# A change to a kernel

A Trainium2 kernel in raw Bass. Each change is traced through the code before it is run; then its result is given, and at the end why.

## The inputs

From the reference program:

~~~python
D_MODEL = 1024
BATCH = 1
SEQ = 512
DEPTH = 2
DEC_BATCH = 8
DEC_SEQ = 4
PAST_LEN = 2048
PAGE_SIZE = 128
N_A_LAYERS = DEPTH // 2
N_B_LAYERS = DEPTH - N_A_LAYERS
POOL_WINDOWS = (2, 4, 8, 16)
POOL_GROUPS = len(POOL_WINDOWS)
POOL_GROUP_DIM = D_MODEL // POOL_GROUPS
POOL_PAD = max(POOL_WINDOWS) - 1
DIL_PATTERNS = ((128, 1), (512, 4), (2048, 16))
N_DIL_GROUPS = len(DIL_PATTERNS)
HEAD_DIM = 64
HEADS_PER_GROUP = D_MODEL // 128
N_HEADS = N_DIL_GROUPS * HEADS_PER_GROUP
ATTN_GROUP_WIDTH = HEADS_PER_GROUP * HEAD_DIM
Q_WIDTH = N_DIL_GROUPS * ATTN_GROUP_WIDTH
KV_WIDTH = 2 * Q_WIDTH
N_BUCKETS = 32
MAX_DISTANCE = 2048
D_FF = ((8 * D_MODEL // 3 + 127) // 128) * 128
ALPHA = (2.0 * DEPTH) ** 0.25
BETA = (8.0 * DEPTH) ** -0.25
LN_EPS = 1e-5
Q_BLOCK = 128
NEG = -1e30
kernel_name = 'yoco_pool_dilated_macaron_deepnorm_step'
_drawn_inputs = setup_inputs
def setup_inputs(seed: int = 0) -> dict:
    key = jax.random.key(seed)
    ks = jax.random.split(key, 20)
    def nrm(k, shape, scale):
        return jax.random.normal(k, shape, jnp.float32) * scale
    x_prompt = nrm(ks[0], (BATCH, SEQ, D_MODEL), 1.0)
    x_sample = nrm(ks[1], (DEC_BATCH, DEC_SEQ, D_MODEL), 1.0)
    state_pool = nrm(ks[2], (N_A_LAYERS, DEC_BATCH, POOL_PAD, D_MODEL), 1.0)
    caches = [nrm(ks[3 + g], (DEC_BATCH, min(w, PAST_LEN), 2, HEADS_PER_GROUP, HEAD_DIM), 1.0)
              for g, (w, _) in enumerate(DIL_PATTERNS)]
    ln_g = 1.0 + nrm(ks[6], (DEPTH, 3, D_MODEL), 0.05)
    ln_b = nrm(ks[7], (DEPTH, 3, D_MODEL), 0.02)
    ffn_w13 = nrm(ks[8], (DEPTH, 2, D_MODEL, 2 * D_FF), D_MODEL ** -0.5)
    ffn_w2 = nrm(ks[9], (DEPTH, 2, D_FF, D_MODEL), (D_FF ** -0.5) * BETA)
    pool_w_in = nrm(ks[10], (N_A_LAYERS, D_MODEL, D_MODEL), D_MODEL ** -0.5)
    pool_w_grp = nrm(ks[11], (N_A_LAYERS, POOL_GROUPS, POOL_GROUP_DIM, POOL_GROUP_DIM), POOL_GROUP_DIM ** -0.5)
    pool_scale = 1.0 + nrm(ks[12], (N_A_LAYERS, D_MODEL), 0.1)
    pool_w_out = nrm(ks[13], (N_A_LAYERS, D_MODEL, D_MODEL), (D_MODEL ** -0.5) * BETA)
    kv_scale = jnp.array([1.0, BETA], jnp.float32)[None, None, :, None]
    attn_w_kv = (nrm(ks[14], (D_MODEL, N_DIL_GROUPS, 2, ATTN_GROUP_WIDTH), D_MODEL ** -0.5) * kv_scale).reshape(D_MODEL, KV_WIDTH)
    attn_w_q = nrm(ks[15], (N_B_LAYERS, D_MODEL, Q_WIDTH), D_MODEL ** -0.5)
    attn_w_o = nrm(ks[16], (N_B_LAYERS, ATTN_GROUP_WIDTH, D_MODEL), (ATTN_GROUP_WIDTH ** -0.5) * BETA)
    rel_bias = nrm(ks[17], (N_BUCKETS, N_HEADS), 0.3)
    return {'x_prompt': x_prompt, 'x_sample': x_sample, 'state_pool': state_pool,
            'cache_kv_w128': caches[0], 'cache_kv_w512': caches[1], 'cache_kv_w2048': caches[2],
            'ln_g': ln_g, 'ln_b': ln_b, 'ffn_w13': ffn_w13, 'ffn_w2': ffn_w2,
            'pool_w_in': pool_w_in, 'pool_w_grp': pool_w_grp, 'pool_scale': pool_scale, 'pool_w_out': pool_w_out,
            'attn_w_kv': attn_w_kv, 'attn_w_q': attn_w_q, 'attn_w_o': attn_w_o, 'rel_bias': rel_bias}
def setup_inputs(seed=0):
    import zlib
    import numpy as np
    out = dict(_drawn_inputs(seed))
    spreads = {}
    factors = {'cache_kv_w128': 3.27, 'cache_kv_w512': 3.046, 'cache_kv_w2048': 3.248, 'rel_bias': 6.792}
    for name, (base, spread) in spreads.items():
        noise = np.random.default_rng([zlib.crc32(name.encode()), seed]).standard_normal(out[name].shape)
        drawn = base * np.exp(spread * noise) if base else spread * noise
        out[name] = __import__('jax').numpy.asarray(drawn.astype(out[name].dtype))
    for name, factor in factors.items():
        out[name] = (out[name] * factor).astype(out[name].dtype)
    return out
~~~

## The kernel

This version passes the check below. Parts that the changes do not touch are left out, as marked.

~~~python
import math
from contextlib import ExitStack
import concourse.bass as bass
import numpy as np
from concourse import mybir
F32 = mybir.dt.float32
F32R = mybir.dt.float32r
ACT = mybir.ActivationFunctionType
ALU = mybir.AluOpType
AX_X = mybir.AxisListType.X
P = 128
D, SEQ, DEC_B, DEC_S = 1024, 512, 8, 4
SAMP = DEC_B * DEC_S
T = SEQ + SAMP
HALF = T // 2
DC = D // P
# ... lines 17 to 19 left out
PAD = 15
DH = 64
HEADS = 8
GW = HEADS * DH
GC = GW // P
NG = 3
DIL = (1, 4, 16)
# ... lines 27 to 32 stand in the diff
NEG = -1e30
RP = 384
SK = NG * (P + SAMP)
NCK = 9
BW = 16 + SAMP
PG, PB, PS = 0, 48, 96
NPAR = 104
STAGES = [("up0", 22, 8), ("down0", 8, 11), ("pin", 4, 8), ("pgrp", 1, 8), ("pout", 4, 8),
# ... lines 41 to 44 left out
RES = ("down0", "pout", "down1", "down2", "wo", "down3")
UNITS = {n: u for n, u, _ in STAGES}
KT = {n: k for n, _, k in STAGES}
# ... lines 48 to 58 left out
def shape_constants():
    table = np.zeros((NBUCKET + 1, NG, RP), np.float32)
    for x in range(RP):
        for g in range(NG):
# ... lines 63 to 65 left out
            else:
                d = 127 - x
                step = DIL[g] // DIL[1]
# ... lines 69 to 93 left out
class Steps:
    def __init__(self, sem):
        self.sem, self.n, self.i, self.start = sem, 0, None, 0
    def add(self, instruction, k=1):
        instruction.then_inc(self.sem, k)
        self.n += k
    def value(self):
        if self.i is None:
            return self.n
        return self.start + self.per * self.i + (self.n - self.start)
# ... lines 104 to 108 left out
def build(nc, A, O):
    ctx = ExitStack()
    names = [0]
    def sb(where, name, shape, dt=F32):
        return where.enter_context(nc.sbuf_tensor("t_" + name, shape, dt))
    def sem(name):
        return ctx.enter_context(nc.semaphore(name))
    with ctx:
# ... lines 117 to 123 left out
        ident = sb(ctx, "ident", [P, P])
        invd = sb(ctx, "inv_d", [P, P])
        par = sb(ctx, "params", [P, NPAR])
        eps = sb(ctx, "eps", [P, 1])
# ... lines 128 to 132 left out
        elem = sb(ctx, "elementwise", [P, 3 * T])
        sg, hf, sq = (elem[:, j * T:(j + 1) * T] for j in range(3))
        tab = sb(ctx, "bias_rows", [HEADS, NG, RP])
        s_bias = sb(ctx, "samp_bias", [P, NG * (P + BW)])
        s_sc = sb(rq, "samp_scores", [P, NG, 256])
        q_lo = sb(rq, "q_rows_lo", [SAMP, 2 * GW], F32R)
# ... lines 139 to 145 stand in the diff
        s_stat = work[:, 1920:1928]
        s_nk = work[0:SAMP, 1928:1928 + NG * 256]
        p_key = elem[:, 0:NG * 256]
        p_nk = elem[0:SAMP, NG * 256:2 * NG * 256]
        hist = sb(ctx, "history", [P, DC, DEC_B * PAD])
        inv = sb(ctx, "inv_count", [P, 4, 16])
        rx = ExitStack()
        xhi = sb(rx, "x_hi", [P, DC, T], F32R)
        xlo = sb(rx, "x_lo", [P, DC, T], F32R)
# ... lines 155 to 159 left out
        ptok = sb(rh, "par_tok", [NPAR, P])
# ... lines 161 to 188 left out
        ot = sb(hq, "o_feat", [P, GC, T])
# ... lines 190 to 196 left out
        ohi = sb(rh, "o_hi", [P, GC, T], F32R)
        olo = sb(rh, "o_lo", [P, GC, T], F32R)
        rh.close()
        ytok = sb(rh, "y_tok", [P, QB + 1, D])
# ... lines 201 to 215 left out
        ps = [ctx.enter_context(nc.psum_tensor(f"pair{j}", [P, 2, 512], F32)) for j in range(4)]
        pa, pb, pc, pd = ps
        def halves(t):
            return t[:, :, 0:HALF]
        def split(t):
            return t.rearrange("p (a n) -> p a n", a=2)
# ... lines 222 to 228 left out
        w_used = [sem(f"w_used{s}") for s in range(2)]
        consts_in = sem("consts_in")
        xtok_in = sem("xtok_in")
        ptok_in = sem("ptok_in")
        consts_made = sem("consts_made")
        par_t = sem("par_transposed")
        par_ok = sem("par_ready")
        in_t = sem("in_transposed")
        in_evac = sem("in_evacuated")
        x_ready = sem("x_parts_ready")
        act_step = sem("act_step")
        dve_step = sem("dve_step")
        pool_step = sem("pool_step")
        res_made = sem("residual_made")
        sq_made = sem("squares_made")
        acc_made = sem("sums_made")
# ... lines 245 to 253 stand in the diff
        gate_silu = sem("gate_silu")
        h_made = sem("hidden_made")
        h_hi_made = sem("hidden_hi_made")
        h_lo_made = sem("hidden_lo_made")
# ... lines 258 to 328 left out
        o_ready = sem("o_ready")
        ohi_ok = sem("ohi_ok")
        y_t = sem("y_t")
        y_ok = [sem(f"y_ok{s}") for s in range(2)]
        y_out = sem("y_out")
        b0_in = [sem(f"b0_in{h}") for h in range(2)]
        done = sem("outputs_done")
# ... lines 336 to 354 left out
        def _(sp):
# ... lines 356 to 371 left out
            def stream(stage, i):
                for s in range(2):
                    if not (stage == "up0" and first_turn(i)):
                        sp.wait_ge(lo_made[s], FIRST[stage] + i)
                    sp.dma_start(raw[s][:, 0:KT[stage], :], unit_source(stage, s, i)).then_inc(raw_in[s], 16)
            def stream_all(stage, start=0):
                with sp.Fori(start, UNITS[stage]) as i:
# ... lines 379 to 384 stand in the diff
            for stage in ("down0", "pin", "pgrp", "pout", "up1", "down1"):
                stream_all(stage)
            stream("up2", 0)
            stream("up2", 1)
            sp.wait_ge(x_ready, 4 * DC)
            for n, part in enumerate((xhi, xlo)):
# ... lines 391 to 394 left out
            sp.wait_ge(res_made, DC * RES.index("down2") + DC)
# ... lines 396 to 399 left out
            def kt_store(i, s):
                g, j = i // 4, i % 4
                if j < 2:
                    sp.wait_ge(kv_evac[s], i + 1)
                    sp.dma_start(kt_d.ap()[g * GC + 2 * j + s], kvt[s][:, 0:SEQ]).then_inc(kt_out[s], 16)
            def kv_store(i, s):
                g, col = i // 4, ((i % 4) * 2 + s) * P
                sp.wait_ge(kv_tok[s], 2 * i + 2)
                if g == 0:
                    sp.dma_start(kv0_d.ap().rearrange("(j p) n -> p j n", p=P)[:, :, col:col + P],
                                 kvp[s][:]).then_inc(kv_out[s], 16)
                    sp.dma_start(O["kv_p0"].rearrange("b w k h d -> (b w) (k h d)")[:, col:col + P],
                                 kvp[s][:, QB - 1, :]).then_inc(kv_out[s], 16)
# ... lines 413 to 417 left out
            def bias0(r, h, first=False):
                if not first:
                    sp.wait_ge(s_ok, HEADS * (r - 1) + 4 * h + 4)
# ... lines 421 to 443 left out
            for s in range(2):
                sp.wait_ge(w_used[s], FIRST["wo"])
# ... lines 446 to 465 left out
            out_p = O["y_p"].rearrange("b (j p) d -> p (b j) d", p=P)
            for j in range(QB):
                sp.wait_ge(y_ok[0], j + 1)
                sp.wait_ge(y_ok[1], j + 1)
                sp.dma_start(out_p[:, j, :], ytok[:, j, :]).then_inc(y_out, 16)
            sp.wait_ge(y_ok[0], QB + 1)
# ... lines 472 to 478 stand in the diff
                sp.wait_ge(kv_out[s], 32 * UNITS["kv"])
                sp.wait_ge(kt_out[s], 16 * UNITS["kv"] // 2)
            sp.wait_ge(kvn_out, 16 * NG)
        @block.tensor
        def _(pe):
            def products(out, s, kt, hi, lo, first=True, last=True, each=None, at=0):
                for k in range(kt):
                    if each:
                        each(k)
                    for n, (w, a) in enumerate(((whi[s], hi), (whi[s], lo), (wlo[s], hi))):
                        for j in range(2):
                            m = nc.tensor.matmul(out[:, j, 0:HALF], w[:, at + k, :], a(k)[:, j * HALF:(j + 1) * HALF],
                                                 start=first and k == 0 and n == 0,
                                                 stop=last and k == kt - 1 and n == 2)
                return m
# ... lines 494 to 497 left out
            def first_units(stage, count):
                for s in range(2):
                    pe.wait_ge(lo_made[s], FIRST[stage] + 1)
                for k in range(DC):
                    pe.wait_ge(x_ready, count - DC + k + 1)
                    for s in range(2):
                        for n, (w, a) in enumerate(((whi[s], xhi), (whi[s], xlo), (wlo[s], xhi))):
                            for j in range(2):
                                m = nc.tensor.matmul(ps[s][:, j, 0:HALF], w[:, k, :],
                                                     a[:, k, j * HALF:(j + 1) * HALF],
                                                     start=k == 0 and n == 0, stop=k == DC - 1 and n == 2)
# ... lines 509 to 516 stand in the diff
                    pe.wait_ge(in_evac, c - 1)
                for j in range(QB):
# ... lines 519 to 524 stand in the diff
                    pe.wait_ge(lo_made[0], base + i + 1)
                    pe.wait_ge(gate_silu, FC * f + i)
                    products(pa, 0, DC, stream_x, stream_xl).then_inc(w_used[0], 1)
                    pe.wait_ge(lo_made[1], base + i + 1)
                    pe.wait_ge(h_made, FC * f + i)
                    products(pb, 1, DC, stream_x, stream_xl).then_inc(w_used[1], 1)
# ... lines 531 to 533 left out
            def down(stage):
                f, base = int(stage[4]), FIRST[stage]
                def chunk(i, out, first=False):
                    for s in range(2):
# ... lines 538 to 540 left out
                        elif s == 0:
                            pe.wait_ge(res_made, DC * RES.index(stage) + i - 1)
                        products(out, s, KH, lambda k: hhi[:, KH * s + k, :], lambda k: hlo[:, KH * s + k, :],
                                 first=s == 0, last=s == 1).then_inc(w_used[s], 1)
                chunk(0, pa, True)
                chunk(1, pb, True)
# ... lines 547 to 560 stand in the diff
                    turn(0, True)
                with pe.Fori(1, UNITS[stage]) as i:
# ... lines 563 to 580 stand in the diff
                m = nc.tensor.transpose(pd[:, c // 4, (c % 4) * n:(c % 4 + 1) * n], sttok[:, c * P:(c + 1) * P],
                                        ident[0:n, 0:n])
            m.then_inc(st_t, 1)
            pe.wait_ge(tab_in, 64)
            pe.wait_ge(rb_copied, 4)
            pe.wait_ge(par_ok, 1)
            pe.wait_ge(in_evac, DC)
# ... lines 588 to 598 left out
            pe.wait_ge(in_evac, DC)
            ready = DC
# ... lines 601 to 604 left out
            linear("pin", stream_x, stream_xl, lambda s, i: pe.wait_ge(u_evac, 2 * i - 1 + s), ready)
# ... lines 606 to 609 left out
            for g in range(4):
                for s in range(2):
# ... lines 612 to 617 left out
                    m.then_inc(w_used[s] if g == 3 else z_done, 1)
            pe.wait_ge(z_ready, DC)
            linear("pout", lambda k: zhi[:, k, :], lambda k: zlo[:, k, :],
                   lambda s, i: pe.wait_ge(res_made, DC * RES.index("pout") + 2 * i - 1 + s))
# ... lines 622 to 631 left out
            linear("q", stream_x, stream_xl, lambda s, i: pe.wait_ge(q_evac, 2 * i - 1 + s), ready)
            def kv_units(s, i, first=False, each=None):
# ... lines 634 to 636 left out
                products(ps[s], s, DC, lambda k: yhi[:, k, :], lambda k: ylo[:, k, :], each=each) \
                    .then_inc(w_used[s], 1)
# ... lines 639 to 653 left out
            def key_scores(b, s):
                pe.wait_ge(qb_ok, b + 1)
                pe.wait_ge(kc_ok, b + 1)
                for c in range(GC):
                    at = HALF + c * 2 * DEC_S
                    m = nc.tensor.matmul(pa[:, 1, at:at + 2 * DEC_S], k_t[:, c * P:(c + 1) * P], q_b[s][:, c, :],
                                         start=False, stop=False,
                                         skip_group_check=True)
# ... lines 662 to 726 left out
            for k in range(2):
                for g in range(NG):
                    at = NG * P + g * SAMP
# ... lines 730 to 733 left out
            for g in range(NG):
                for k in range(2):
                    at = (g % 2) * 256 + k * P
# ... lines 737 to 743 left out
            for c in range(GC):
                for g in range(NG):
                    at = g * 2 * GW + GW + c * P
# ... lines 747 to 771 left out
            def scores(r, h, first):
                c, lo = h // 2, DH * (h % 2)
# ... lines 774 to 793 left out
            def turn_probs(r, h, first):
                pe.wait_ge(p_ok, HEADS * r + h + 1)
                if not (first and h < 2):
                    pe.wait_ge(pt_ok, HEADS * r + h - 1)
# ... lines 798 to 800 left out
            def values(r, h, first):
                pe.wait_ge(pt_ok, HEADS * r + h + 1)
# ... lines 803 to 806 left out
                for g in (1, 2):
                    nc.tensor.matmul(out, pt[:, (g + 1) * P:(g + 2) * P], v_p[g][:, r, cols], start=g == 1, stop=False,
                                     skip_group_check=True)
# ... lines 810 to 817 left out
            def tile(r, first, last):
                lag = 2 if first else 0
                for h in range(HEADS):
                    turn_probs(r, h, first)
                    if h + 2 < HEADS:
                        scores(r, h + 2, first)
                    elif not last:
                        scores(r + 1, h + 2 - HEADS, False)
                    if first and h == 0:
                        pe.wait_ge(v_in, 16 * NG)
                    if lag <= h < lag + 6:
                        n = h - lag
                        sample_values(r, n // 3, range(n % 3 * 3, n % 3 * 3 + 3))
                    values(r, h, first)
                sample_outputs(r)
                pe.wait_ge(on_ok, r + 1)
                if not first:
                    pe.wait_ge(ot_ok, r)
                for c in range(GC):
                    m = nc.tensor.transpose(pc[:, 1, c * P:(c + 1) * P], o_n[:, c * P:(c + 1) * P], ident[:])
                m.then_inc(on_t, 1)
            pe.wait_ge(kt_in, 32)
            pe.wait_ge(snv_ok, 1)
            scores(0, 0, True)
            scores(0, 1, True)
            tile(0, True, False)
# ... lines 844 to 867 stand in the diff
            def round_hi(stage, s, i):
                if stage is None:
                    return
                u = FIRST[stage] + i
                act.wait_ge(raw_in[s], 16 * (u + 1))
                if not (stage == "up0" and first_turn(i)):
                    act.wait_ge(w_used[s], u)
                nc.scalar.activation(whi[s][:, 0:KT[stage], :], raw[s][:, 0:KT[stage], :], ACT.Copy) \
                    .then_inc(hi_made[s], 1)
            def turns(n, stage, body):
                body(0, stage, 1)
# ... lines 879 to 894 stand in the diff
            act.wait_ge(sb_mm, 1)
            nc.scalar.activation(s_bias[:, 0:NG * P], pc[:, 0, 0:NG * P], ACT.Copy).then_inc(sb_evac, 1)
            act.wait_ge(st_t, 1)
            nc.scalar.activation(hist[:].rearrange("p (a c) n -> p a (c n)", a=2), pd[:, :, 0:4 * DEC_B * PAD],
                                 ACT.Copy).then_inc(st_evac, 1)
            def up(stage):
                f, base = int(stage[2]), FIRST[stage]
                def turn(i, nxt, j):
                    if first_turn(i):
                        round_hi(nxt, 0, j)
                    act.wait_ge(w_used[0], base + i + 1)
                    if not first_turn(i):
                        act.wait_ge(h_made, FC * f + i)
                    nc.scalar.activation(split(sg[:]), halves(pa), ACT.Silu).then_inc(gate_silu, 1)
# ... lines 909 to 912 left out
                    nc.scalar.activation(hhi[:, i, :], hf[:], ACT.Copy).then_inc(h_hi_made, 1)
                turns(FC, stage, turn)
            def square(stage, c, i):
                act.wait_ge(res_made, DC * RES.index(stage) + i + 1)
                if not first_turn(i):
                    act.wait_ge(acc_made, ACCS * RES.index(stage) + 2 * i)
                nc.scalar.activation(sq[:], x[:, c, :], ACT.Square).then_inc(sq_made, 1)
            def root_table():
                nc.scalar.activation(root[:], eps[:], ACT.Sqrt)
            def down(stage):
                def turn(i, nxt, j):
                    round_hi(nxt, 0, j)
                    round_hi(nxt, 1, j)
                    square(stage, i, i)
# ... lines 927 to 937 stand in the diff
                                  scale=par[:, PG + k * DC + c:PG + k * DC + c + 1])
                    if stage != "down3":
                        nc.scalar.activation(xhi[:, c, :], x[:, c, :], ACT.Identity, **affine)
                    nc.scalar.activation(x[:, c, :], x[:, c, :], ACT.Identity, **affine).then_inc(ln_x, 1)
                if (AFTER[stage] or "")[:2] == "up":
                    nc.scalar.activation(root[:], eps[:], ACT.Silu)
# ... lines 944 to 946 left out
            def pin(i, nxt, j):
                for s in range(2):
                    c = 2 * i + s
                    round_hi(nxt, s, j)
                    act.wait_ge(w_used[s], FIRST["pin"] + i + 1)
# ... lines 952 to 971 left out
            for c in range(DC):
# ... lines 973 to 975 left out
                else:
                    act.wait_ge(w_used[s], FIRST["pgrp"] + 1)
# ... lines 978 to 981 left out
                act.wait_ge(act_step, step.value())
                nc.scalar.activation(zhi[:, c, :], zf[:], ACT.Copy).then_inc(z_scaled, 1)
# ... lines 984 to 1009 left out
            def kv_chunk(s, i, stored, nxt, j, first=False, keys=None, b=None):
# ... lines 1011 to 1018 left out
                nc.scalar.activation(split(kvt[s][:]), halves(ps[s]), ACT.Copy).then_inc(kv_evac[s], 1)
# ... lines 1020 to 1035 left out
            nc.scalar.activation(q_hi[:], pc[0:SAMP].rearrange("p a n -> p (a n)"), ACT.Copy).then_inc(qhi_ok, 1)
# ... lines 1037 to 1054 left out
            nc.scalar.activation(s_nk[:, 0:512], pb[0:SAMP, 0, :], ACT.Copy).then_inc(snk_ok, 1)
            nc.scalar.activation(s_nk[:, 512:768], pb[0:SAMP, 1, 0:256], ACT.Copy).then_inc(snk_ok, 1)
# ... lines 1057 to 1061 left out
            for dst, src in ((p_key, pb[:]), (p_nk, pa[0:SAMP])):
                nc.scalar.activation(dst[:, 0:512], src[:, 0, :], ACT.Copy).then_inc(pkey_ok, 1)
                nc.scalar.activation(dst[:, 512:768], src[:, 1, 0:256], ACT.Copy).then_inc(pkey_ok, 1)
            def exps(r, h, first):
                act.wait_ge(s_ok, HEADS * r + h + 1)
                if not (first and h < 2):
                    act.wait_ge(pt_done, HEADS * r + h - 1)
                nc.scalar.activation(p_p[h % 2][:], s_p[h % 2][:], ACT.Exp, bias=a_stat[:, 1, r, h:h + 1],
                                     accum_out=a_stat[:, 2, r, h:h + 1]).then_inc(p_ok, 1)
            def turned(r, h, first):
                act.wait_ge(pt_done, HEADS * r + h + 1)
                if not (first and h < 2):
                    act.wait_ge(pv_done, HEADS * r + h - 1)
                nc.scalar.activation(pt_p[h % 2][:], pb[:, h % 2, :], ACT.Copy).then_inc(pt_ok, 1)
# ... lines 1076 to 1081 stand in the diff
                act.wait_ge(on_t, r + 1)
                tokens = ot[:, :, 0:SEQ].rearrange("p c (q r) -> p c q r", r=QB)
# ... lines 1084 to 1096 stand in the diff
            down("down3")
            norm("down3", 5)
# ... lines 1099 to 1105 stand in the diff
            def round_lo(stage, s, i):
                if stage is None:
                    return
                k = KT[stage]
                dve.wait_ge(hi_made[s], FIRST[stage] + i + 1)
                nc.vector.tensor_tensor(wlo[s][:, 0:k, :], raw[s][:, 0:k, :], whi[s][:, 0:k, :].bitcast(F32),
                                        ALU.subtract).then_inc(lo_made[s], 1)
            def turns(n, stage, body):
                body(0, stage, 1)
                with dve.Fori(1, n - 1) as i:
                    body(i, stage, i + 1)
                body(n - 1, AFTER[stage], 0)
            nc.vector.memset(invd[:], 1.0 / D).then_inc(consts_made, 1)
# ... lines 1119 to 1124 stand in the diff
            dve.wait_ge(rb_copied, 2)
            n = NBUCKET + 1
            def heads(g):
                return rbx[:, g * HEADS:(g + 1) * HEADS].rearrange("k (c h) -> k c h", c=GC).unsqueeze(1) \
                    .to_broadcast([n, 4, GC, 2])
            for v in range(6):
                for i in range(DEC_S) if v >= DEC_S else (v,):
                    m = nc.vector.tensor_copy(
# ... lines 1133 to 1142 stand in the diff
                f, base = int(stage[2]), FIRST[stage]
                def turn(i, nxt, j):
                    round_lo(nxt, 0, j)
                    dve.wait_ge(w_used[1], base + i + 1)
# ... lines 1147 to 1149 left out
                    nc.vector.tensor_tensor(split(hf[:]), split(sg[:]), halves(pb), ALU.mult).then_inc(h_made, 1)
# ... lines 1151 to 1155 left out
            def residual(stage, out, c, scale, s, used):
                dve.wait_ge(w_used[s], used)
                nc.vector.scalar_tensor_tensor(out=split(x[:, c, :]), in0=halves(out), scalar=scale,
                                               in1=split(x[:, c, :]), op0=ALU.mult, op1=ALU.add) \
                    .then_inc(res_made, 1)
            def down(stage):
                base = FIRST[stage]
                def pair(i, last):
                    for h in range(2):
                        nxt, j = (AFTER[stage], 0) if last and h else (stage, i + h + 1)
                        round_lo(nxt, 0, j)
                        residual(stage, ps[h], i + h, 0.5 / ALPHA, 1, base + i + h + 1)
                        round_lo(nxt, 1, j)
                with dve.Fori(0, DC - 2, 2) as i:
# ... lines 1170 to 1188 stand in the diff
                    low(stage, DC - 1)
            def low(stage, c):
                dve.wait_ge(ln_x, DC * RES.index(stage) + c + 1)
                nc.vector.tensor_tensor(xlo[:, c, :], x[:, c, :], xhi[:, c, :].bitcast(F32), ALU.subtract) \
                    .then_inc(x_ready, 1)
            up("up0")
# ... lines 1195 to 1198 left out
            def pin(i, nxt, j):
                for s in range(2):
# ... lines 1201 to 1210 left out
                    dve.wait_ge(dve_step, step.value())
                    dve.wait_ge(u_evac, c + 1)
                    src, w = e, 1
                    for level in range(g + 1):
# ... lines 1215 to 1219 left out
                        dve.wait_ge(dve_step, step.value())
# ... lines 1221 to 1226 left out
                    dve.wait_ge(dve_step, step.value())
# ... lines 1228 to 1230 left out
                    dve.wait_ge(dve_step, step.value())
                    step.add(nc.vector.tensor_copy(phi[:, c, :], diff[:, 0:T]))
                    dve.wait_ge(dve_step, step.value())
# ... lines 1234 to 1319 left out
            dve.wait_ge(dve_step, step.value())
            step.add(nc.vector.reduce_max(s_stat[:, 0:2], s_row, axis=AX_X))
            dve.wait_ge(dve_step, step.value())
            nc.vector.tensor_scalar(s_stat[:, 2:4], s_stat[:, 0:2], -1.0, None, ALU.mult).then_inc(smax_ok, 1)
            dve.wait_ge(sexp_ok, 2)
            step.add(nc.vector.reciprocal(s_stat[:, 6:8], s_stat[:, 4:6]))
            dve.wait_ge(dve_step, step.value())
# ... lines 1327 to 1347 left out
            def sample_values(r):
# ... lines 1349 to 1351 left out
                nc.vector.tensor_copy(o_s, pd[0:64, 0, :]).then_inc(sv_evac, 1)
# ... lines 1353 to 1360 left out
            def head(r, h):
                dve.wait_ge(s_done, HEADS * r + h + 1)
                dve.wait_ge(b0_in[h // 4], 64 * (r + 1))
                b = h % 2
                if not (first_turn(r) and h < 2):
                    dve.wait_ge(p_ok, HEADS * r + h - 1)
                nc.vector.tensor_tensor(s_p[b][:, 0:256], pa[:, b, 0:256], b0[:, h, :], ALU.add)
                step.add(nc.vector.tensor_tensor(s_p[b][:, 256:512], pa[:, b, 256:512], b12[:, h, :], ALU.add))
                dve.wait_ge(dve_step, step.value())
                step.add(nc.vector.reduce_max(a_stat[:, 0, r, h:h + 1], s_p[b][:], axis=AX_X))
                dve.wait_ge(dve_step, step.value())
                nc.vector.tensor_scalar(a_stat[:, 1, r, h:h + 1], a_stat[:, 0, r, h:h + 1], -1.0, None, ALU.mult) \
                    .then_inc(s_ok, 1)
            def tile(r, last):
                for h in range(HEADS):
# ... lines 1376 to 1381 stand in the diff
                sample_values(r)
                dve.wait_ge(pv_done, HEADS * (r + 1))
                if not first_turn(r):
                    dve.wait_ge(on_t, r)
                nc.vector.tensor_tensor(o_n[:].rearrange("p (h d) -> p h d", d=DH),
                                        pc[:, 0, :].rearrange("p (h d) -> p h d", d=DH),
                                        a_stat[:, 3, r, :].unsqueeze(2).to_broadcast([P, HEADS, DH]), ALU.mult) \
                    .then_inc(on_ok, 1)
                sample_outputs(r)
            dve.wait_ge(kvn_out, 16 * NG)
            dve.wait_ge(b12_in, 32)
            tile(0, False)
            with dve.Fori(1, QB - 1) as r:
                step.turn(r - 1, 2 * HEADS + 1)
# ... lines 1396 to 1405 stand in the diff
            down("down3")
            norm("down3", last=True)
# ... lines 1408 to 1414 stand in the diff
                nc.gpsimd.memset(accs[:], 0.0).then_inc(acc_zero, 1)
                nc.gpsimd.memset(accq[:], 0.0).then_inc(acc_zero, 1)
                pool.wait_ge(acc_zero, 2 * RES.index(stage) + 2)
                base = RES.index(stage)
                def add(c):
                    if not first_turn(c):
                        pool.wait_ge(acc_made, ACCS * base + 2 * c)
                    pool.wait_ge(res_made, DC * base + c + 1)
                    nc.gpsimd.tensor_tensor(accs[:], accs[:], x[:, c, :], ALU.add).then_inc(acc_made, 1)
                    pool.wait_ge(sq_made, DC * base + c + 1)
                    nc.gpsimd.tensor_tensor(accq[:], accq[:], sq[:], ALU.add).then_inc(acc_made, 1)
                add(0)
                with pool.Fori(1, DC - 1) as c:
# ... lines 1428 to 1434 stand in the diff
            centre("down0")
            pool.wait_ge(utok_ok, 1)
            pool.dma_start(O["pool_p"][0, 0, :, :], utok[0:PAD, :]).then_inc(utok_out, 16)
            pool.dma_start(O["pool_s"][0, :, PAD - DEC_S:PAD, :], utok[PAD:PAD + SAMP, :]).then_inc(utok_out, 16)
# ... lines 1439 to 1447 left out
            def load(b, first, rest, kv, into):
                pool.dma_start(first, c0[b, :, kv, :]).then_inc(into, 16)
                pool.dma_start(rest[:, 0:4, :], c1[b, :, :, kv, :]).then_inc(into, 16)
                pool.dma_start(rest[:, 4:8, :], c2[b, :, 0:DEC_S, kv, :]).then_inc(into, 16)
# ... lines 1452 to 1455 left out
            def queries(b, s):
                nc.gpsimd.tensor_copy(sel[s][:], ident[0:SAMP, bass.ds(DEC_S * b, DEC_S)].unsqueeze(2)
                                      .to_broadcast([SAMP, DEC_S, P]))
                nc.gpsimd.tensor_copy(q_b[s][:], q_bd[:, 0:GC, bass.ds(2 * DEC_S * b, 2 * DEC_S)]).then_inc(qb_ok, 1)
            for s in range(2):
                pool.wait_ge(w_used[s], FIRST["kv"])
# ... lines 1462 to 1466 left out
            for h in range(2):
                part = slice(DH * h, DH * h + DH)
                nc.gpsimd.tensor_copy(q_bd[part].rearrange("p c (t h) -> p c t h", h=2)[:, :, :, h],
                                      qt[part, :, SEQ:T]).then_inc(qbd_ok, 1)
# ... lines 1471 to 1478 left out
            for s in range(2):
                pool.wait_ge(w_used[s], FIRST["wo"])
# ... lines 1481 to 1484 left out
            def probs(b, s):
# ... lines 1486 to 1488 left out
                tiles = p_b[s][:, 1:, :].rearrange("p (g i) n -> p g i n", g=2)
# ... lines 1490 to 1500 left out
            probs(1, 1)
            with pool.Fori(1, DEC_B // 2) as n:
                for s in range(2):
# ... lines 1504 to 1510 stand in the diff
            centre("down3")
OUTPUTS = [("y_p", (1, SEQ, D)), ("y_s", (DEC_B, DEC_S, D)), ("pool_p", (1, 1, PAD, D)), ("pool_s", (1, DEC_B, PAD, D)),
           ("kv_p0", (1, 128, 2, HEADS, DH)), ("kv_p1", (1, SEQ, 2, HEADS, DH)), ("kv_p2", (1, SEQ, 2, HEADS, DH)),
           ("kv_s0", (DEC_B, DEC_S, 2, HEADS, DH)), ("kv_s1", (DEC_B, DEC_S, 2, HEADS, DH)),
           ("kv_s2", (DEC_B, DEC_S, 2, HEADS, DH))]
def kernel(**inputs):
# ... lines 1517 to 1519 left out
    arrays, A, O = {}, {}, {}
    for name, a in {**inputs, **shape_constants()}.items():
        a = np.ascontiguousarray(a)
        arrays["in_" + name] = a
        A[name] = nc.dram_tensor("in_" + name, a.shape, mybir.dt.from_np(a.dtype), kind="ExternalInput").ap()
    for name, shape in OUTPUTS:
        O[name] = nc.dram_tensor("out_" + name, shape, F32, kind="ExternalOutput").ap()
# ... lines 1527 to 1529 left out
~~~

## The check

Each version is built for the chip and then run in the instruction-level simulator with its race detector on. The run must end, and the outputs must be finite and agree with the reference within bounds. A version can fail by a data race, a semaphore race, a deadlock, NaN or inf, wrong values, a read of memory that it has not written, or a refusal by the build. The simulator fills memory that was never written with NaN and refuses most reads of bytes that still belong to an earlier tile.

## Change 1, to the kernel above

~~~diff
--- before.py
+++ after.py
@@ -27,6 +27,8 @@
 WIN = (128, 512, 2048)
 NKEY = 129
 NBUCKET, MAXDIST = 32, 2048
+LN_TILES = [(0, 0, P), (P, P, P), (HALF - P, 2 * P, HALF - 2 * P),
+            (HALF, HALF, P), (HALF + P, HALF + P, P), (T - P, HALF + 2 * P, HALF - 2 * P)]
 QB = SEQ // P
 ALPHA = (2.0 * 2) ** 0.25
 LN_EPS = 1e-5 / ALPHA ** 2
@@ -139,7 +141,8 @@
         sel += [sb(rq, "one_hot1", [SAMP, DEC_S, P], F32R)]
         rq.close()
         work = sb(ctx, "work", [P, 5 * T])
-        accs, accq, mean, var, rstd = (work[:, j * T:(j + 1) * T] for j in range(5))
+        accs, accq, mean = (work[:, j * T:(j + 1) * T] for j in range(3))
+        ln_tok = sb(ctx, "norm_tokens", [P, 4, len(LN_TILES)])
         s_row = work[:, 768:768 + 2 * SK].rearrange("p (k n) -> p k n", k=2)
         p_b = [work[:, n * NCK * 32:(n + 1) * NCK * 32].rearrange("p (t n) -> p t n", t=NCK) for n in range(2)]
         o_s = work[0:2 * 32, 768:768 + GW]
@@ -245,9 +248,11 @@
         acc_zero = sem("sums_zero")
         stats = sem("norm_sums")
         ln_mean = sem("norm_mean")
-        ln_sq = sem("norm_mean_squared")
         ln_var = sem("norm_var")
         ln_std = sem("norm_std")
+        ln_inv = sem("norm_inverse_std")
+        ln_spread = sem("norm_spread")
+        ln_m = sem("norm_mean_spread")
         ln_sub = sem("norm_centred")
         ln_t = sem("norm_scaled")
         ln_x = sem("norm_out")
@@ -379,6 +384,7 @@
                     stream(stage, i)
             stream("up0", 0)
             stream_all("up0", 1)
+            sp.dma_start(O["pool_s"][0, :, 0:PAD - DEC_S, :], A["state_pool"][0, :, DEC_S:PAD, :]).then_inc(done, 16)
             sp.wait_ge(tab_evac, NG)
             for g in range(NG):
                 sp.dma_start(tab_d.ap()[g], tab[:, g, :].unsqueeze(1).to_broadcast([HEADS, P, RP])).then_inc(tab_out, 16)
@@ -472,7 +478,6 @@
             sp.wait_ge(y_ok[1], QB + 1)
             sp.dma_start(O["y_s"].rearrange("b t d -> (b t) d"), ytok[0:SAMP, QB, :]).then_inc(y_out, 16)
             sp.wait_ge(y_out, 16 * (QB + 1))
-            sp.dma_start(O["pool_s"][0, :, 0:PAD - DEC_S, :], A["state_pool"][0, :, DEC_S:PAD, :]).then_inc(done, 16)
             sp.wait_ge(done, 16)
             sp.wait_ge(utok_out, 32)
             for s in range(2):
@@ -509,8 +514,6 @@
                         if k == DC - 1:
                             m.then_inc(w_used[s], 1)
             pe.wait_ge(consts_in, 32)
-            pe.wait_ge(ptok_in, 48)
-            nc.tensor.transpose(pc[:, 0, 0:NPAR], ptok[:], ident[0:NPAR, 0:NPAR]).then_inc(par_t, 1)
             pe.wait_ge(xtok_in, 32)
             for c in range(DC):
                 if c >= 2:
@@ -519,6 +522,8 @@
                     nc.tensor.transpose(ps[c % 2][:, 0, j * P:(j + 1) * P], xtok[:, j, c * P:(c + 1) * P], ident[:])
                 nc.tensor.transpose(ps[c % 2][:, 1, 0:SAMP], xtok[0:SAMP, 4, c * P:(c + 1) * P],
                                     ident[0:SAMP, 0:SAMP]).then_inc(in_t, 1)
+            pe.wait_ge(ptok_in, 48)
+            nc.tensor.transpose(pc[:, 0, 0:NPAR], ptok[:], ident[0:NPAR, 0:NPAR]).then_inc(par_t, 1)
             def up(stage, ready):
                 f, base = int(stage[2]), FIRST[stage]
                 def turn(i):
@@ -547,14 +552,15 @@
                 with pe.Fori(2, DC, 2) as i:
                     chunk(i, pa)
                     chunk(i + 1, pb)
-            def linear(stage, hi, lo, evac, ready=None):
+            def linear(stage, hi, lo, evac, ready=None, each=None):
                 base = FIRST[stage]
                 def turn(i, first):
                     for s in range(2):
                         pe.wait_ge(lo_made[s], base + i + 1)
                         if not first:
                             evac(s, i)
-                        products(ps[s], s, KT[stage], hi, lo).then_inc(w_used[s], 1)
+                        products(ps[s], s, KT[stage], hi, lo, each=each if first and s == 0 else None) \
+                            .then_inc(w_used[s], 1)
                 if ready:
                     first_units(stage, ready)
                 else:
@@ -563,18 +569,28 @@
                     turn(i, False)
             def norm(stage):
                 n = RES.index(stage)
-                def add(out, a, first):
-                    for j in range(2):
-                        m = nc.tensor.matmul(out[:, j, 0:HALF], invd[:], a[:, j * HALF:(j + 1) * HALF],
-                                             start=first, stop=not first)
+                def add(bank, a, first):
+                    for i, (t0, _, _) in enumerate(LN_TILES):
+                        m = nc.tensor.matmul(pa[:, bank, i:i + 1], a[:, t0:t0 + P], invd[:, 0:1],
+                                             start=first and i == 0, stop=False, skip_group_check=True)
+                    return m
+                def spread(out, k):
+                    for i, (t0, at, size) in enumerate(LN_TILES):
+                        m = nc.tensor.matmul(out[:, at // HALF, at % HALF:at % HALF + size],
+                                             ln_tok[:, k, i:i + 1].to_broadcast([P, P]),
+                                             ident[:, at - t0:at - t0 + size], start=True, stop=True)
                     return m
                 pe.wait_ge(acc_made, ACCS * (n + 1))
-                add(pc, accs, True)
-                add(pd, accq, True)
+                add(0, accs, True)
+                add(1, accq, True)
                 pe.wait_ge(res_made, DC * (n + 1))
-                add(pc, x[:, DC - 1, :], False).then_inc(stats, 1)
+                add(0, x[:, DC - 1, :], False).then_inc(stats, 1)
                 pe.wait_ge(sq_made, DC * (n + 1))
-                add(pd, sq, False).then_inc(stats, 1)
+                add(1, sq, False).then_inc(stats, 1)
+                pe.wait_ge(ln_mean, n + 1)
+                spread(pc, 0).then_inc(ln_spread, 1)
+                pe.wait_ge(ln_inv, n + 1)
+                spread(pd, 3).then_inc(ln_spread, 1)
             pe.wait_ge(st_in, 16)
             for c in range(DC):
                 n = DEC_B * PAD
@@ -844,24 +860,26 @@
             with pe.Fori(1, QB - 1) as r:
                 tile(r, False, False)
             tile(QB - 1, False, True)
-            pe.wait_ge(o_ready, 1)
             linear("wo", lambda k: ohi[:, k, :], lambda k: olo[:, k, :],
-                   lambda s, i: pe.wait_ge(res_made, DC * RES.index("wo") + 2 * i - 1 + s))
+                   lambda s, i: pe.wait_ge(res_made, DC * RES.index("wo") + 2 * i - 1 + s),
+                   each=lambda k: pe.wait_ge(o_ready, k + 1))
             norm("wo")
             ready += DC
             up("up3", ready)
             down("down3")
             norm("down3")
-            pe.wait_ge(ln_x, DC * RES.index("down3") + DC)
-            for j in range(QB + 1):
-                if j >= 2:
-                    pe.wait_ge(y_ok[0], j - 1)
-                    pe.wait_ge(y_ok[1], j - 1)
-                n, t0 = (P, j * P) if j < QB else (SAMP, SEQ)
-                for c in range(DC):
-                    m = nc.tensor.transpose(ps[j % 2][0:n, c // 4, (c % 4) * P:(c % 4 + 1) * P], x[:, c, t0:t0 + n],
+            for c in range(DC):
+                pe.wait_ge(ln_x, DC * RES.index("down3") + c + 1)
+                for j in range(QB):
+                    m = nc.tensor.transpose(ps[j][:, c // 4, (c % 4) * P:(c % 4 + 1) * P], x[:, c, j * P:(j + 1) * P],
                                             ident[:])
-                m.then_inc(y_t, 1)
+                    if c == DC - 1:
+                        m.then_inc(y_t, 1)
+            for s in range(2):
+                pe.wait_ge(y_ok[s], 1)
+            for c in range(DC):
+                m = nc.tensor.transpose(pa[0:SAMP, c // 4, (c % 4) * P:(c % 4 + 1) * P], x[:, c, SEQ:T], ident[:])
+            m.then_inc(y_t, 1)
         @block.scalar
         def _(act):
             step = Steps(act_step)
@@ -879,16 +897,17 @@
                 with act.Fori(1, n - 1) as i:
                     body(i, stage, i + 1)
                 body(n - 1, AFTER[stage], 0)
-            round_hi("up0", 0, 0)
-            round_hi("up0", 1, 0)
-            act.wait_ge(par_t, 1)
-            nc.scalar.activation(par[:], pc[:, 0, 0:NPAR], ACT.Copy).then_inc(par_ok, 1)
             for c in range(DC):
+                if c == 4:
+                    round_hi("up0", 0, 0)
+                    round_hi("up0", 1, 0)
                 act.wait_ge(in_t, c + 1)
                 nc.scalar.activation(x[:, c, 0:SEQ], ps[c % 2][:, 0, :], ACT.Copy)
                 step.add(nc.scalar.activation(x[:, c, SEQ:T], ps[c % 2][:, 1, 0:SAMP], ACT.Copy))
                 act.wait_ge(act_step, step.value())
                 nc.scalar.activation(xhi[:, c, :], x[:, c, :], ACT.Copy).then_inc(in_evac, 1)
+            act.wait_ge(par_t, 1)
+            nc.scalar.activation(par[:], pc[:, 0, 0:NPAR], ACT.Copy).then_inc(par_ok, 1)
             act.wait_ge(tab_mm, 1)
             for g, src in enumerate((pa[:, 0, :], pa[:, 1, :], pb[:, 0, :])):
                 nc.scalar.activation(tab[:, g, :], src[0:HEADS, 0:RP], ACT.Copy).then_inc(tab_evac, 1)
@@ -927,11 +946,10 @@
                 root_table()
                 turns(DC, stage, turn)
             def norm(stage, k):
-                act.wait_ge(stats, 2 * RES.index(stage) + 1)
-                nc.scalar.activation(split(var[:]), halves(pc), ACT.Square).then_inc(ln_sq, 1)
-                nc.scalar.activation(split(mean[:]), halves(pc), ACT.Copy).then_inc(ln_mean, 1)
                 act.wait_ge(ln_var, RES.index(stage) + 1)
-                nc.scalar.activation(rstd[:], var[:], ACT.Sqrt, bias=eps[:, 0:1]).then_inc(ln_std, 1)
+                nc.scalar.activation(ln_tok[:, 2, :], ln_tok[:, 1, :], ACT.Sqrt, bias=eps[:, 0:1]).then_inc(ln_std, 1)
+                act.wait_ge(ln_spread, 2 * RES.index(stage) + 1)
+                nc.scalar.activation(split(mean[:]), halves(pc), ACT.Copy).then_inc(ln_m, 1)
                 for c in range(DC):
                     act.wait_ge(ln_t, DC * RES.index(stage) + c + 1)
                     affine = dict(bias=par[:, PB + k * DC + c:PB + k * DC + c + 1],
@@ -1076,6 +1094,9 @@
             def tile(r, first):
                 exps(r, 0, first)
                 for h in range(HEADS):
+                    if isinstance(r, int) and r == QB - 1 and h == HEADS - 1:
+                        round_hi("wo", 0, 0)
+                        round_hi("wo", 1, 0)
                     if h + 1 < HEADS:
                         exps(r, h + 1, first)
                     turned(r, h, first)
@@ -1084,13 +1105,13 @@
                 nc.scalar.activation(tokens[:, :, :, r], pc[:, 1, :].rearrange("p (c q) -> p c q", c=GC), ACT.Copy) \
                     .then_inc(ot_ok, 1)
             tile(0, True)
-            with act.Fori(1, QB) as r:
+            with act.Fori(1, QB - 1) as r:
                 tile(r, False)
-            round_hi("wo", 0, 0)
-            round_hi("wo", 1, 0)
+            tile(QB - 1, False)
             act.wait_ge(ot_ok, QB)
             act.wait_ge(ots_ok, QB)
-            nc.scalar.activation(ohi[:], ot[:], ACT.Copy).then_inc(ohi_ok, 1)
+            for c in range(GC):
+                nc.scalar.activation(ohi[:, c, :], ot[:, c, :], ACT.Copy).then_inc(ohi_ok, 1)
             residual_pair("wo")
             norm("wo", 4)
             up("up3")
@@ -1099,7 +1120,7 @@
             for j in range(QB + 1):
                 n = P if j < QB else SAMP
                 act.wait_ge(y_t, j + 1)
-                nc.scalar.activation(ytok[0:n, j, 0:512], ps[j % 2][0:n, 0, :], ACT.Copy).then_inc(y_ok[0], 1)
+                nc.scalar.activation(ytok[0:n, j, 0:512], ps[j % QB][0:n, 0, :], ACT.Copy).then_inc(y_ok[0], 1)
         @block.vector
         def _(dve):
             step = Steps(dve_step)
@@ -1119,6 +1140,12 @@
             nc.vector.memset(eps[:], LN_EPS).then_inc(consts_made, 1)
             nc.vector.memset(rbx[NBUCKET:NBUCKET + 1, :], NEG).then_inc(rb_copied, 1)
             nc.vector.memset(rb_s[:], 0.0).then_inc(rb_copied, 1)
+            def x_low(chunks):
+                for c in chunks:
+                    dve.wait_ge(in_evac, c + 1)
+                    nc.vector.tensor_tensor(xlo[:, c, :], x[:, c, :], xhi[:, c, :].bitcast(F32), ALU.subtract) \
+                        .then_inc(x_ready, 1)
+            x_low(range(4))
             round_lo("up0", 0, 0)
             round_lo("up0", 1, 0)
             dve.wait_ge(tab_in, 64)
@@ -1133,10 +1160,7 @@
                         rb_s[:, v, :].rearrange("k (b c i h) -> k b c i h", b=4, c=GC, h=2)[:, :, :, i, :],
                         heads(max(0, v - 3)))
             m.then_inc(rb_copied, 2)
-            for c in range(DC):
-                dve.wait_ge(in_evac, c + 1)
-                nc.vector.tensor_tensor(xlo[:, c, :], x[:, c, :], xhi[:, c, :].bitcast(F32), ALU.subtract) \
-                    .then_inc(x_ready, 1)
+            x_low(range(4, DC))
             dve.wait_ge(sb_mm, 1)
             nc.vector.tensor_tensor(s_bias[:, NG * P:], pc[:, 1, 0:NG * BW], smask[:], ALU.add).then_inc(sbn_ok, 1)
             def up(stage):
@@ -1170,19 +1194,28 @@
                     pair(i, False)
                 pair(DC - 2, True)
             def norm(stage, last=False):
-                dve.wait_ge(stats, 2 * RES.index(stage) + 2)
-                dve.wait_ge(ln_sq, RES.index(stage) + 1)
-                nc.vector.tensor_tensor(split(var[:]), halves(pd), split(var[:]), ALU.subtract).then_inc(ln_var, 1)
-                dve.wait_ge(ln_mean, RES.index(stage) + 1)
+                n, tiles = RES.index(stage), len(LN_TILES)
+                dve.wait_ge(stats, 2 * n + 1)
+                nc.vector.tensor_copy(ln_tok[:, 0, :], pa[:, 0, 0:tiles]).then_inc(ln_mean, 1)
+                dve.wait_ge(ln_mean, n + 1)
+                step.add(nc.vector.tensor_tensor(ln_tok[:, 1, :], ln_tok[:, 0, :], ln_tok[:, 0, :], ALU.mult))
+                dve.wait_ge(dve_step, step.value())
+                dve.wait_ge(stats, 2 * n + 2)
+                nc.vector.tensor_tensor(ln_tok[:, 1, :], pa[:, 1, 0:tiles], ln_tok[:, 1, :], ALU.subtract) \
+                    .then_inc(ln_var, 1)
+                dve.wait_ge(ln_std, n + 1)
+                nc.vector.reciprocal(ln_tok[:, 3, :], ln_tok[:, 2, :]).then_inc(ln_inv, 1)
+                dve.wait_ge(ln_m, n + 1)
                 for c in range(EARLY):
-                    nc.vector.tensor_tensor(x[:, c, :], x[:, c, :], mean[:], ALU.subtract)
-                dve.wait_ge(ln_std, RES.index(stage) + 1)
-                step.add(nc.vector.reciprocal(rstd[:], rstd[:]))
+                    m = nc.vector.tensor_tensor(x[:, c, :], x[:, c, :], mean[:], ALU.subtract)
+                step.add(m)
                 dve.wait_ge(dve_step, step.value())
+                dve.wait_ge(ln_spread, 2 * n + 2)
                 for c in range(DC):
                     if c >= EARLY:
                         dve.wait_ge(ln_sub, (DC - EARLY) * RES.index(stage) + c - EARLY + 1)
-                    nc.vector.tensor_tensor(x[:, c, :], x[:, c, :], rstd[:], ALU.mult).then_inc(ln_t, 1)
+                    nc.vector.tensor_tensor(split(x[:, c, :]), split(x[:, c, :]), halves(pd), ALU.mult) \
+                        .then_inc(ln_t, 1)
                     if c >= 1 and not last:
                         low(stage, c - 1)
                 if not last:
@@ -1376,6 +1409,9 @@
                     head(r, h)
                     if h % 2 and not last:
                         qk_tile(r + 1, h // 2)
+                if last:
+                    round_lo("wo", 0, 0)
+                    round_lo("wo", 1, 0)
                 dve.wait_ge(p_ok, HEADS * (r + 1))
                 step.add(nc.vector.reciprocal(a_stat[:, 3, r, :], a_stat[:, 2, r, :]))
                 dve.wait_ge(dve_step, step.value())
@@ -1396,10 +1432,10 @@
                 tile(r, False)
                 step.turns(QB - 2)
             tile(QB - 1, True)
-            round_lo("wo", 0, 0)
-            round_lo("wo", 1, 0)
-            dve.wait_ge(ohi_ok, 1)
-            nc.vector.tensor_tensor(olo[:], ot[:], ohi[:].bitcast(F32), ALU.subtract).then_inc(o_ready, 1)
+            for c in range(GC):
+                dve.wait_ge(ohi_ok, c + 1)
+                nc.vector.tensor_tensor(olo[:, c, :], ot[:, c, :], ohi[:, c, :].bitcast(F32), ALU.subtract) \
+                    .then_inc(o_ready, 1)
             residual_pair("wo")
             norm("wo")
             up("up3")
@@ -1408,7 +1444,7 @@
             for j in range(QB + 1):
                 n = P if j < QB else SAMP
                 dve.wait_ge(y_t, j + 1)
-                nc.vector.tensor_copy(ytok[0:n, j, 512:D], ps[j % 2][0:n, 1, :]).then_inc(y_ok[1], 1)
+                nc.vector.tensor_copy(ytok[0:n, j, 512:D], ps[j % QB][0:n, 1, :]).then_inc(y_ok[1], 1)
         @block.gpsimd
         def _(pool):
             def sums(stage):
@@ -1428,7 +1464,7 @@
                     add(c)
             def centre(stage):
                 pool.wait_ge(stats, 2 * RES.index(stage) + 2)
-                pool.wait_ge(ln_mean, RES.index(stage) + 1)
+                pool.wait_ge(ln_m, RES.index(stage) + 1)
                 for c in range(EARLY, DC):
                     nc.gpsimd.tensor_tensor(x[:, c, :], x[:, c, :], mean[:], ALU.subtract).then_inc(ln_sub, 1)
             sums("down0")
@@ -1504,7 +1540,7 @@
                     pool.wait_ge(sv_done, 2 * n + s - 1)
                     load_values(2 * n + s, s)
                     probs(2 * n + s, s)
-            pool.wait_ge(o_ready, 1)
+            pool.wait_ge(o_ready, GC)
             sums("wo")
             centre("wo")
             sums("down3")
~~~

### Trace

1. Hunks in order.
- `LN_TILES`: six (t0, at, size) triples.
- `var` and `rstd` go; `ln_tok` [P, 4, 6] arrives.
- Semaphores: `ln_sq` goes; `ln_inv`, `ln_spread`, `ln_m` arrive.
- SP: the `pool_s` copy from `state_pool` moves to the start, still on `done`.
- PE: the `ptok` transpose into `pc` moves behind the x transposes; `linear` gains `each`.
- PE `norm`: sums go to `pa` banks 0 and 1, one column per tile; `spread` writes `pc` and `pd`.
- PE tail: `wo` waits on `o_ready` per chunk; output transposes run c outermost into `ps[0..3]`, then the samples into `pa`.
- ACT: `round_hi("up0")` moves to c == 4, `par` follows the loop, `norm` is rewritten, `round_hi("wo")` moves into the last tile, `ohi` is made per chunk, `ps[j % QB]` is read.
- DVE: `x_low` is split, `norm` reads `halves(pd)` in each scaling, `round_lo("wo")` moves, `olo` is per chunk.
- Pool: `centre` waits on `ln_m`; the `o_ready` wait becomes GC.

2. Do the tiles name the right tokens? P = 128, T = 544 and HALF = 272 give (0,0,128), (128,128,128), (144,256,16), (272,272,128), (400,400,128), (416,528,16). Tile 2 uses `ident[:, 112:128]`: output column n takes `ln_tok` partition 112+n, which is token 144+112+n = 256+n, placed at bank 0 columns 256:272. Tile 5 takes token 416+112+n = 528+n into bank 1 columns 256:272. The mapping is right, and every column of `halves(pc)` and `halves(pd)` is written.

3. Do the accumulations survive in a shared bank? In `add`, only i == 0 of the first call has start set. By the Trainium skill's PSUM page, that clears the bits of the whole bank, so columns 1 to 5 overwrite and the second call adds. In `spread` each matmul starts alone and completes its own columns; a later start clears bits, not data. The values hold.

4. Is `pa` free when `add(0, accs, True)` writes it, before the wait on `res_made`? Chunk 6 is the last in `pa`. The Pool add of chunk 6 waits `res_made >= DC*base + 7`, and PE waits for all of `acc_made`, so the DVE read of `pa` has finished. Chunk 7 sits in `pb`. Closed.

5. Can the new norm chain lock? DVE waits stats 2n+1, copies column 0 and increments `ln_mean`; PE has already issued both sums and spreads `pc`. DVE waits stats 2n+2 and increments `ln_var`; ACT makes `ln_std`; DVE makes `ln_inv`; PE spreads `pd`; ACT waits `ln_spread` 2n+1 and makes `ln_m`, which DVE and Pool await. No cycle. The row-1 square, an intermediate within DVE, is followed by a `dve_step` wait before its reuse.

6. Startup: DVE `x_low(range(4))` needs `in_evac` 4. ACT delivers chunks 0 to 3 before `round_hi`, which needs only `raw_in`. PE at c waits `in_evac` c-1 and advances with it. `par_t` comes after all the transposes, and ACT waits for it after its loop. This closes. Which later tensor reuses `ptok`'s bytes is partly in omitted lines, so nothing is claimed there.

7. `wo`: ACT reaches `round_hi` at h = 7 of tile 3, after `exps(3, 7)`, which was issued at h = 6. DVE reaches `round_lo` after `head(3, 7)`, on whose `s_ok` that exp waits. Both proceed. `ohi_ok` and `o_ready` reach GC = 4; `each` waits for 1, 2, 3, 4 in the first unit with s = 0, and later products follow on PE. Pool waits for 4. Whether the `wo` rounding buffers overlay sample data lies in omitted lines.

8. Does a reader of `pd` outlive the norm on PE's side? The reciprocal spread now stays in PSUM, and DVE does, for c = 0 to 7, `nc.vector.tensor_tensor(split(x[:, c, :]), split(x[:, c, :]), halves(pd), ALU.mult)`. For norms followed by `first_units`, PE next writes `pa` and `pb`, and its last `x_ready` wait needs `low` of chunk 7, issued after that multiplication and dependent on its `ln_t` through `ln_x`. Those norms are closed.

9. The last norm has no such gate. In the tail at c = 0 PE waits `ln_x >= DC*RES.index("down3") + 1`, meaning ACT has finished only chunk 0, whose `ln_t` came from the first DVE multiplication. It then transposes j = 0..3 into `ps[j][:, 0, 0:128]`. `pa, pb, pc, pd = ps`, so j = 3 is `pd[:, 0, 0:128]`, bank 0 of the tensor holding 1/std for tokens 0 to 127. DVE multiplications 1 to 7 still read `halves(pd)`, banks 0 and 1, columns 0:272.

10. Could another wait order these accesses? Before c = 0, PE has `ln_spread`'s own inputs and `ln_x` of chunk 0; neither depends on DVE multiplication 1 or later. DVE waits `ln_sub` from Pool for the later chunks and nothing from the PE tail. In a middle trip, c = 4, PE needs `ln_x` of chunk 4 and writes bank 1 columns 0:128, while multiplications 5 to 7 may read them. At c = 7, multiplication 7 is done, but the earlier writes were not held. The removed line `pe.wait_ge(ln_x, DC * RES.index("down3") + DC)` was the gate for all eight. Even when the accesses miss each other in time, multiplication 7 reads transposed x data in place of 1/std if it runs after the c = 0 transpose.

11. `pc` at j = 2 is different: ACT copies it to `mean` and increments `ln_m` before any multiplication, so its read is finished. `pa` in the sample turn waits both `y_ok[s]` at 1, matching its j = 0 readers. Each of the other `ps[j]` is read once after `y_t` j+1.

12. Weighing: no build refusal and no lock appears in the printed lines. The unordered PE write against DVE reads of `pd` in the tail of `down3` is present on every schedule, with the same bank and the same bytes. Wrong outputs would follow from it, but the race detector should report the overlap first. The forecast is a data race on `pd`.

Verdict before the run: it fails with a data race (chance of passing: 3 in 100).

### Result

The version failed with a data race.

~~~text
PsumBankConflict: PSUM bank conflict (core 0): PE WRITE(pair3) and the earlier DVE READ(pair3) both use PSUM bank 6, partitions 0-31, and nothing orders them: the earlier instruction is DVE instruction #1180 and engine PE is only synchronized with DVE instructions through #1176.
Prior Instruction I-10668 : DVE TensorTensor wait:S[norm_centred]>=27 out=[dt.float32@t_stream_set+2176:[[4352, 128], [1, 544]]] in=[dt.float32@t_stream_set+2176:[[4352, 128], [1, 544]], dt.float32@pair3_set:[[1024, 128], [512, 2], [1, 272]]] op=AluOpType.mult  update:S[norm_scaled]++1
Current Instruction I-6912 :  PE Matmult out=[dt.float32@pair3_set:[[1024, 128], [1, 128]]] in=[dt.float32@t_ident_set:[[128, 128], [1, 128]], dt.float32@t_stream_set+384:[[4352, 128], [1, 128]]] start_tensor_calc=True stop_tensor_calc=True is_transpose=True tile_size=(128, 128) tile_position=(0, 0) 
~~~

## Trying a fix

Step 9 found it: PE's I-6912 writes chunk 0, tokens 384:512, into `pair3` (`pd`), bank 6, unordered against DVE #1180, the chunk 4 multiplication; PE is synchronized through #1176. Only `pd` needs all eight multiplications finished; step 11 clears `pc` and `pa`, so deferring j = 3 suffices.

~~~diff
--- before.py
+++ after.py
@@ -871,9 +871,12 @@
             for c in range(DC):
                 pe.wait_ge(ln_x, DC * RES.index("down3") + c + 1)
-                for j in range(QB):
+                for j in range(QB - 1):
                     m = nc.tensor.transpose(ps[j][:, c // 4, (c % 4) * P:(c % 4 + 1) * P], x[:, c, j * P:(j + 1) * P],
                                             ident[:])
                     if c == DC - 1:
                         m.then_inc(y_t, 1)
+            for c in range(DC):
+                m = nc.tensor.transpose(pd[:, c // 4, (c % 4) * P:(c % 4 + 1) * P], x[:, c, (QB - 1) * P:SEQ], ident[:])
+            m.then_inc(y_t, 1)
             for s in range(2):
                 pe.wait_ge(y_ok[s], 1)
~~~

The `pd` transposes now follow the `ln_x` wait for chunk 7, which ACT raises only after the last `ln_t`, so all DVE reads of `pd` precede them. `y_t` still rises in the order j = 0 to 3, then the samples, five in all, and no wait depends on itself. `pa`, `pb` and `pc` are already free at c = 0. A fault in the sample turn or in the final values could still show, but none is visible. Chance of passing: 92 in 100.

The patched version passed the check.

The run confirms that holding the `pd` transposes until chunk 7's `ln_x` clears the race and leaves the outputs within bounds; the patched version was not run on a chip. The patch cures the fault. It gives up the overlap of the j = 3 transposes with the scaling; those for j = 0, 1 and 2 stay per chunk.

## Why change 1 failed

The deciding rule is the Trainium skill's PSUM page: a TensorE write and a VectorE read of one bank and quadrant must be ordered. It reports a collision error and wrong data on trn2, and an early transpose also overwrites 1/std, so a chip is exposed to harm (not run). Formerly `rstd` lay in SBUF, the tail first waited for all eight `ln_x`, and it wrote only `ps[j % 2]`.

The trace in hindsight. The forecast was right. Steps 9 and 10 decided it: the wait for chunk 0's `ln_x` covers one multiplication of eight, and at c = 0 no other wait orders PE after the rest. Step 11's clearing of `pc` agrees with the patched version, which leaves it in the early loop. The try cites step 11 for `pa` as well, but that step treats `pa` only in the sample turn. At j = 0 `pa` is free because PE has waited for `ln_inv`, which follows DVE's reads of the sums, and at j = 1 `pb` is free because PE has waited for all of `res_made`. Two wordings are off without bearing on the forecast: in step 5 the copy takes all six columns of `pa[:, 0, 0:tiles]`, not one, and in step 11 each `ps[j]` is read twice, bank 0 of the pair by ACT and bank 1 by DVE. Its pass also settles, for the simulator only, the doubts that steps 6 and 7 left to unprinted lines: reuse of the bytes of `ptok` and overlays of the `wo` rounding buffers.

To carry over. When an operand stays in PSUM through a loop of reads, check that the next PE write to that bank and quadrant waits for the last read; a per-chunk wait that replaces a whole-stage wait covers only the chunks already counted.
